# A change to a kernel

A Trainium2 kernel in Tile for eight cores. Each change is traced through the code before it is run; then its result is given, and at the end why.

## The inputs

From the reference program:

~~~python
D_MODEL = 1024
BATCH = 1
SEQ = 2048
DEPTH = 1
LRU_WIDTH = D_MODEL
LRU_BLOCKS = 16
LRU_BLOCK_W = LRU_WIDTH // LRU_BLOCKS
CONV_WIDTH = 4
LRU_C = 8.0
HEAD_DIM = 64
N_Q_HEADS = 16
N_KV_HEADS = 2
GQA_GROUP = N_Q_HEADS // N_KV_HEADS
ATTN_WIDTH = N_Q_HEADS * HEAD_DIM
KV_WIDTH = N_KV_HEADS * HEAD_DIM
WINDOW = 128
BLOCK = 128
IN_WIDTH = 2 * LRU_WIDTH + ATTN_WIDTH + 2 * KV_WIDTH
MIX_WIDTH = LRU_WIDTH + ATTN_WIDTH
D_FF = 4 * D_MODEL
EPS = 1e-6
NEG_INF = -1e30
kernel_name = "hymba_rglru_swa_sink_hybrid"
_drawn_inputs = setup_float32
def setup_float32(seed: int = 0) -> dict:
    key = jax.random.key(0)
    ks = jax.random.split(key, 24)
    f32 = jnp.float32
    def nrm(k, shape, scale):
        return jax.random.normal(k, shape, f32) * scale
    def gain(k, n):
        return jnp.ones((DEPTH, n), f32) + 0.02 * jax.random.normal(k, (DEPTH, n), f32)
    x = jax.random.normal(ks[0], (BATCH, SEQ, D_MODEL), f32)
    base = jax.random.uniform(ks[9], (DEPTH, LRU_WIDTH), f32, minval=0.9, maxval=0.999)
    s = base ** (1.0 / LRU_C)
    lru_lambda = jnp.log(s) - jnp.log1p(-s)
    return {
        "x": x,
        "norm_mix_g": gain(ks[1], D_MODEL),
        "w_in": nrm(ks[2], (DEPTH, D_MODEL, IN_WIDTH), D_MODEL ** -0.5),
        "conv_w": nrm(ks[3], (DEPTH, CONV_WIDTH, LRU_WIDTH), CONV_WIDTH ** -0.5),
        "conv_b": nrm(ks[4], (DEPTH, LRU_WIDTH), 0.02),
        "w_gate_a": nrm(ks[5], (DEPTH, LRU_BLOCKS, LRU_BLOCK_W, LRU_BLOCK_W), LRU_BLOCK_W ** -0.5),
        "b_gate_a": nrm(ks[6], (DEPTH, LRU_WIDTH), 0.02),
        "w_gate_x": nrm(ks[7], (DEPTH, LRU_BLOCKS, LRU_BLOCK_W, LRU_BLOCK_W), LRU_BLOCK_W ** -0.5),
        "b_gate_x": nrm(ks[8], (DEPTH, LRU_WIDTH), 0.02),
        "lru_lambda": lru_lambda,
        "attn_sinks": nrm(ks[10], (DEPTH, N_Q_HEADS), 0.5),
        "lru_out_g": gain(ks[11], LRU_WIDTH),
        "attn_out_g": gain(ks[12], ATTN_WIDTH),
        "w_out": nrm(ks[13], (DEPTH, MIX_WIDTH, D_MODEL), MIX_WIDTH ** -0.5),
        "norm_mlp_g": gain(ks[14], D_MODEL),
        "w_mlp_up": nrm(ks[15], (DEPTH, D_MODEL, D_FF), D_MODEL ** -0.5),
        "w_mlp_down": nrm(ks[16], (DEPTH, D_FF, D_MODEL), D_FF ** -0.5),
        "norm_final_g": jnp.ones((D_MODEL,), f32) + 0.02 * jax.random.normal(ks[17], (D_MODEL,), f32),
    }
def setup_float32(seed=0):
    import zlib
    import numpy as np
    out = dict(_drawn_inputs(seed))
    spreads = {}
    factors = {'b_gate_a': 8.0,
     'b_gate_x': 8.0,
     'attn_sinks': 8.0,
     'lru_out_g': 5.394,
     'attn_out_g': 5.409,
     'norm_mlp_g': 3.805,
     'norm_final_g': 2.88}
    for name, (base, spread) in spreads.items():
        noise = np.random.default_rng([zlib.crc32(name.encode()), seed]).standard_normal(out[name].shape)
        drawn = base * np.exp(spread * noise) if base else spread * noise
        out[name] = __import__('jax').numpy.asarray(drawn.astype(out[name].dtype))
    for name, factor in factors.items():
        out[name] = (out[name] * factor).astype(out[name].dtype)
    return out
def setup_inputs():
    return {k: jnp.asarray(v).astype(jnp.bfloat16) for k, v in setup_float32(0).items()}
~~~

## The kernel

This version passes the check below. Lines that stand in the diff are not repeated here, as marked.

~~~python
from contextlib import ExitStack
import numpy as np
import concourse.bass as bass
import concourse.tile as tile
from concourse import mybir
from concourse.libnrt import (
    PhysicalAddress,
    get_dma_mask_from_physical,
    logical_to_physical_core_id,
)
BF = mybir.dt.bfloat16
F32 = mybir.dt.float32
I32 = mybir.dt.int32
ACT = mybir.ActivationFunctionType
ALU = mybir.AluOpType
AX = mybir.AxisListType
P = 128
NEG = -1e30
NC = 8
T = 256
CH = ("core_a", "core_b", "hbm")
def input_shard_spec():
    return {}
def _table():
    t = np.zeros((NC, P, 32), np.float32)
    for r in range(NC):
        t[r, :, 0] = 1.0 if r > 0 else 0.0
        for q in range(NC):
            t[r, :, 8 + q] = 1.0 if (0 < q < r) else 0.0
            t[r, :, 16 + q] = 1.0 if (q > 0 and q >= r) else 0.0
            t[r, :, 24 + q] = 1.0 if q < r else 0.0
    return t
def kernel(tc, ins, outs):
    nc = tc.nc
    out = outs[0]
    x = ins["x"]
    V, S, G, PE = nc.vector, nc.scalar, nc.gpsimd, nc.tensor
    groups = [list(range(8))]
    def after(dependent, dependency):
        tc.add_manual_dep(
            dependent.ins, dependency.ins.name,
            mybir.DependencyInfo(mybir.DependencyClass.NoSync, mybir.DependencyReason.DATA), reason="order",
        )
    pid = nc.partition_id(engines=[mybir.EngineType.SP])
    table = nc.inline_tensor(_table(), name="core_table")
    es_ = ExitStack()
    cp = es_.enter_context(tc.tile_pool(name="const", bufs=1))
    wp = es_.enter_context(tc.tile_pool(name="w", bufs=8))
    ps = es_.enter_context(tc.tile_pool(name="ps", bufs=2, space=bass.MemoryType.PSUM))
# ... lines 50 to 56 stand in the diff
    G.affine_select(out=ident[:], in_=onesf[:], pattern=[[1, P]], compare_op=ALU.is_equal, fill=0.0, base=0, channel_multiplier=-1)
    x_sb = cp.tile([P, 3, 1024], BF, name="x_sb")
    xo = x[0, bass.ds(pid * T, T), :].rearrange("(t p) d -> p t d", p=P)
    rowg = cp.tile([8, P], BF, name="rowg")
    nc.scalar.dma_start(out=rowg[:], in_=ins["norm_mix_g"][0, :].rearrange("(j p) -> j p", p=P))
    rows = cp.tile([64, P], BF, name="rows")
    nc.scalar.dma_start(out=rows[32:64, :], in_=ins["conv_w"][0].rearrange("k (j p) -> (k j) p", p=P))
    sk = cp.tile([P, 16], BF, name="sk")
    for i, n in enumerate(["lru_lambda", "conv_b", "b_gate_a", "b_gate_x"]):
        (nc.scalar if i < 2 else nc.gpsimd).dma_start(out=rows[i * 8 : i * 8 + 8, :], in_=ins[n][0, :].rearrange("(j p) -> j p", p=P))
    nc.gpsimd.dma_start(out=sk[:], in_=ins["attn_sinks"][0:1, :].to_broadcast([P, 16]))
    for t in range(2):
        nc.sync.dma_start(out=x_sb[:, 1 + t, :], in_=xo[:, t, :])
    hrow = (pid * T + (NC * T - P)) % (NC * T)
    nc.sync.dma_start(out=x_sb[:, 0, :], in_=x[0, bass.ds(hrow, P), :])
    pt = cp.tile([P, 32], F32, name="pt")
    nc.sync.dma_start(out=pt[:], in_=table[bass.ds(pid, 1), :, :].rearrange("o p c -> p (o c)"))
    w_in, w_out, w_up, w_dn = ins["w_in"][0], ins["w_out"][0], ins["w_mlp_up"][0], ins["w_mlp_down"][0]
    w_in_r = w_in.rearrange("(k p) e -> p k e", p=P)
    def wchunk():
        return wp.tile([P, 4096], BF, name="wc")
    def load_cols(src_r, c0):
        w = wchunk()
        wv = w[:].rearrange("p (k e) -> p k e", k=8)
        nc.sync.dma_start(out=wv, in_=src_r[:, :, c0 : c0 + 512])
        return wv
    def load_rows(src, r0):
        w = wchunk()
        wv = w[:].rearrange("p (k e) -> p k e", k=4)
# ... lines 86 to 93 stand in the diff
            nc.sync.dma_start(out=gw[two * 64 : two * 64 + 64, gi, :, two * 64 : two * 64 + 64], in_=src[two])
    wkv = cp.tile([P, 8, 256], BF, name="wkv")
    wg = [load_cols(w_in_r, 1024 + i * 512) for i in range(2)]
    nc.sync.dma_start(out=wkv[:], in_=w_in_r[:, :, 3072:3328])
    wq = [load_cols(w_in_r, 2048 + i * 512) for i in range(2)]
    rows2 = cp.tile([24, P], BF, name="rows2")
    for i, n in enumerate(["lru_out_g", "attn_out_g", "norm_mlp_g"]):
# ... lines 101 to 140 stand in the diff
    up = bp.tile([P, 32, T], BF, name="up")
    upf = up[:].rearrange("p m t -> p (m t)")
    dg = upf[:, 0:4096].rearrange("p (k j c) -> p k j c", k=4, j=8)
    xl = upf[:, 4096:6168].rearrange("p (j t) -> p j t", j=8)
# ... lines 145 to 435 stand in the diff
    wd = [load_rows(w_dn, i * 4) for i in range(8)]
    orow = out[0].rearrange("(r t p) d -> t p r d", r=8, t=2)
    is0 = pid == 0
    with tc.collective(replica_groups=groups, shared_outs=[g[:] for g in gath], sems=2) as col:
        for t in range(2):
            xg = op_.tile([P, 2, 512], F32, name=f"xg{t}")
            for dh in range(2):
                ds = slice(dh * 512, dh * 512 + 512)
                pw = ps.tile([P, 512], F32, name="pj", tag="pj", bufs=3)
                for k in range(32):
                    PE.matmul(pw[:], up[:, k, t * P : (t + 1) * P], wd[k // 4][:, k % 4, ds], start=(k == 0), stop=(k == 31))
                V.tensor_tensor(out=x1[:, t, ds], in0=pw[:], in1=x1[:, t, ds], op=ALU.add)
                jk2 = op_.tile([P, 512], BF, name=f"jk2{t}{dh}")
                S.activation(out=jk2[:], in_=x1[:, t, ds], func=ACT.Square, accum_out=stats[:, 12 + t * 2 + dh : 13 + t * 2 + dh])
                if dh == 0:
                    G.tensor_tensor(out=xg[:, 0, :], in0=x1[:, t, ds], in1=gfin[:, ds], op=ALU.mult)
            c = 12 + t * 2
            V.tensor_tensor(out=stats[:, c : c + 1], in0=stats[:, c : c + 1], in1=stats[:, c + 1 : c + 2], op=ALU.add)
            rstd_of(stats[:, c : c + 1], stats[:, 16 + t : 17 + t])
            S.activation(out=ob[t][:, 0:512], in_=xg[:, 0, :], func=ACT.Copy, scale=stats[:, 16 + t : 17 + t])
            V.scalar_tensor_tensor(out=ob[t][:, 512:1024], in0=x1[:, t, 512:1024], scalar=stats[:, 16 + t : 17 + t], in1=gfin[:, 512:1024], op0=ALU.mult, op1=ALU.mult)
            for arm in tc.SwitchCoreId([mybir.EngineType.Pool], n=256):
                rank = arm.logical % 8
                if rank == 0:
                    if t == 0:
                        col.wait_entry_barrier(synchronizes=[])
                    total = 0
                    for r in range(1, 8):
                        src = logical_to_physical_core_id(arm.logical + r, arm.node_id_4)
                        total += bin(get_dma_mask_from_physical(src, int(arm) % 128)).count("1")
                    col.wait_inc(col.sems[t], total, acquire=[gath[t][:]])
                    continue
                dst = logical_to_physical_core_id(arm.logical - rank, arm.node_id_4)
                pa = PhysicalAddress.from_phys(dst, node_id=arm.node_id_4)
                col.remote_dma(
                    gath[t][:, rank, :], ob[t][:], remote_sem=col.sems[t], pid=pa.pnc, routing_id=pa.rid,
                    dma_engine_mask=get_dma_mask_from_physical(int(arm) % 128, dst),
                )
            nc.sync.dma_start(out=orow[t][:, 0, :], in_=ob[t][:], cond=is0)
            nc.sync.dma_start(out=orow[t][:, 1:8, :], in_=gath[t][:, 1:8, :], cond=is0)
    es_.close()
~~~

## The check

Each version is built for the chip and then run in the instruction-level simulator with its race detector on. The run must end, and the outputs must be finite and agree with the reference within bounds. A version can fail by a data race, a semaphore race, a deadlock, NaN or inf, wrong values, a read of memory that it has not written, or a refusal by the build. The simulator fills memory that was never written with NaN and refuses most reads of bytes that still belong to an earlier tile. Tile gives a tile its slot at its first write; tiles of one tag take their slots in the order in which the code first writes them, while other ready work may be reordered; a deadlock over slots is found when the kernel is built. The race detector takes semaphore waits and drains, with what follows from them, as order. Queue order serves between TensorE's matmuls and transposes, except in the row-tile case below; on another engine it does not order a compute instruction's write after an earlier compute instruction's read, whatever the distance. It also counts as data races, when nothing orders them, two engines on one PSUM bank and 32-partition quadrant, reads included; two matmuls from different row tiles of one tiling mode into one bank and quadrant; and two Pool instructions in which different Q7 cores both read or both write the same 16 partitions, the cores being counted from each operand's start partition. A wait on an engine's compute instruction covers its earlier compute instructions. Most reads of SBUF or PSUM bytes last written under another tensor's name are refused, padding included.

## Change 1, to the kernel above

~~~diff
--- before.py
+++ after.py
@@ -50,7 +50,9 @@
     wz = cp.tile([P, 512], BF, name="wz")
     V.memset(wz[:], 0.0)
     onesf = cp.tile([P, P], F32, name="onesf")
-    V.memset(onesf[:], 1.0)
+    G.memset(onesf[:], 1.0)
+    gw = cp.tile([P, 2, 8, P], BF, name="gw")
+    V.memset(gw[:], 0.0)
     mhalf = cp.tile([P, 2], F32, name="mhalf")
     V.memset(mhalf[:], -0.5)
     ident = cp.tile([P, P], BF, name="ident")
@@ -86,8 +88,6 @@
         nc.sync.dma_start(out=wv, in_=src[r0 * P : (r0 + 4) * P, :].rearrange("(k p) e -> p k e", p=P))
         return wv
     wx = [load_cols(w_in_r, i * 512) for i in range(2)]
-    gw = cp.tile([P, 2, 8, P], BF, name="gw")
-    G.memset(gw[:], 0.0)
     for gi, n in enumerate(["w_gate_a", "w_gate_x"]):
         src = ins[n][0].rearrange("(j two) c d -> two c j d", two=2)
         for two in range(2):
@@ -101,40 +101,24 @@
         nc.sync.dma_start(out=rows2[i * 8 : i * 8 + 8, :], in_=ins[n][0, :].rearrange("(j p) -> j p", p=P))
     gfin = cp.tile([P, 1024], BF, name="gfin")
     nc.sync.dma_start(out=gfin[:], in_=ins["norm_final_g"].rearrange("(o d) -> o d", o=1).to_broadcast([P, 1024]))
-    warm = ps.tile([P, 512], F32, name="pj", tag="pj", bufs=3)
-    for i in range(11):
-        PE.matmul(warm[:], wz[:, 0:128], wz[:], start=True, stop=True)
-    zb = cp.tile([P, P], F32, name="zb")
-    V.memset(zb[:], 0.0)
-    c1 = cp.tile([P, P], BF, name="c1")
-    G.affine_select(out=c1[:], in_=zb[:], pattern=[[-1, P]], compare_op=ALU.is_ge, fill=NEG, base=0, channel_multiplier=1)
-    mpf = cp.tile([P, P], F32, name="mpf")
-    G.affine_select(out=mpf[:], in_=onesf[:], pattern=[[1, P]], compare_op=ALU.is_gt, fill=0.0, base=0, channel_multiplier=-1)
-    mp = cp.tile([P, 2, P], I32, name="mp")
-    V.tensor_copy(out=mp[:, 1, :], in_=mpf[:])
-    V.tensor_scalar(out=mp[:, 0, :], in0=mpf[:], scalar1=pt[:, 0:1], scalar2=None, op0=ALU.mult)
+    x1 = cp.tile([P, 2, 1024], F32, name="x1")
+    stats = cp.tile([P, 24], F32, name="stats")
+    gmx = cp.tile([P, 8], F32, name="gmx")
+    pv = cp.tile([P, 64], F32, name="pv")
+    lam, cb, ba, bx = [pv[:, i * 8 : i * 8 + 8] for i in range(4)]
+    cw = pv[:, 32:64]
+    pv2 = cp.tile([P, 24], F32, name="pv2")
+    g_lru, g_att, g_mlp = [pv2[:, i * 8 : i * 8 + 8] for i in range(3)]
+    half = cp.tile([P, 2, 8], F32, name="half")
+    cc = cp.tile([P, 8], F32, name="cc")
+    sp = cp.tile([P, 8], F32, name="sp")
     tiny = cp.tile([P, 1], F32, name="tiny")
     V.memset(tiny[:], 1e-30)
     onesb = cp.tile([P, 1], BF, name="onesb")
     V.memset(onesb[:], 1.0)
-    nsk = cp.tile([P, 16], F32, name="nsk")
-    V.tensor_scalar(out=nsk[:], in0=sk[:], scalar1=-1.0, scalar2=None, op0=ALU.mult)
-    dup = cp.tile([P, 2, 2, 64], BF, name="dup")
-    for g in range(2):
-        for r in range(2):
-            V.tensor_copy(out=dup[:, g, r, :], in_=ident[:, g * 64 : g * 64 + 64])
-    identf = cp.tile([P, P], F32, name="identf")
-    V.tensor_copy(out=identf[:], in_=ident[:])
-    gmx = cp.tile([P, 8], F32, name="gmx")
-    psr = ps.tile([P, 8], BF, name="tp", tag="tp")
-    PE.transpose(psr[:], rowg[:], ident[0:8, 0:8])
-    V.tensor_copy(out=gmx[:], in_=psr[:])
-    x1 = cp.tile([P, 2, 1024], F32, name="x1")
-    stats = cp.tile([P, 24], F32, name="stats")
-    junk = cp.tile([P, 1024], BF, name="junk")
-    def rstd_of(ssq, dst, n=1024, eps=1e-6, w=1):
-        V.tensor_scalar(out=dst, in0=ssq, scalar1=1.0 / n, scalar2=eps, op0=ALU.mult, op1=ALU.add)
-        return G.tensor_tensor(out=dst, in0=dst, in1=mhalf[:, 0:w], op=ALU.pow)
+    def rstd_of(ssq, dst, n=1024, eps=1e-6):
+        G.tensor_scalar(out=dst, in0=ssq, scalar1=1.0 / n, scalar2=eps, op0=ALU.mult, op1=ALU.add)
+        return G.tensor_tensor(out=dst, in0=dst, in1=mhalf[:, 0:1], op=ALU.pow)
     bp = es_.enter_context(tc.tile_pool(name="mlp", bufs=1))
     bp2 = es_.enter_context(tc.tile_pool(name="mlp2", bufs=2))
     hmT = bp.tile([P, 8, T], BF, name="hmT")
@@ -145,291 +129,417 @@
     kd = upf[:, 6168:6936].rearrange("p (g t) -> p g t", g=2)
     kT = upf[:, 6936:7320]
     vs = upf[:, 7320:7710].rearrange("p (b s d) -> p b s d", b=3, s=2)
+    V.memset(vs[:, :, :, 64:65], 1.0)
     es2 = ExitStack()
     ap_ = es2.enter_context(tc.tile_pool(name="acts", bufs=1))
     tp2 = es2.enter_context(tc.tile_pool(name="tmp", bufs=2))
     tp3 = es2.enter_context(tc.tile_pool(name="tmp3", bufs=3))
-    hnT = ap_.tile([P, 8, 384], BF, name="hnT")
-    for t in (1, 2, 0):
+    act = lambda name, shape, dt=BF: ap_.tile(shape, dt, name=name)
+    t2k = lambda name, shape=(P, 1024): tp2.tile(list(shape), BF, name=name, tag="t2k", bufs=4)
+    pj_ = lambda shape, dt=F32: ps.tile(shape, dt, name="pj", tag="pj", bufs=3)
+    tp_ = lambda shape, dt=F32: ps.tile(shape, dt, name="tp", tag="tp", bufs=2)
+    big_ = lambda shape: ps.tile(shape, F32, name="big", tag="big", bufs=3)
+    hnT = act("hnT", [P, 8, 384])
+    xc = act("xc", [P, 8, T])
+    gel = act("gel", [P, 8, T])
+    a_ = act("a_", [P, 8, T], F32)
+    v_ = act("v_", [P, 8, T])
+    bt = act("bt", [P, 8, T])
+    gx = act("gx", [P, 8, T])
+    sta = act("sta", [P, 8], F32)
+    s1 = act("s1", [P, 8], F32)
+    st = cp.tile([P, 2, 8], F32, name="st")
+    qT = act("qT", [P, 8, T])
+    ya = act("ya", [P, 2, 1024])
+    yaT = act("yaT", [P, 8, T])
+    glx = act("glx", [P, 8, P])
+    hlast = act("hlast", [P, 8], F32)
+    order = tc.manual_schedule(engines={mybir.EngineType.PE})
+    order.__enter__()
+    warm = pj_([P, 512])
+    def warmup(n, w=512):
+        for i in range(n):
+            PE.matmul(warm[:, 0:w], wz[:, 0:128], wz[:, 0:w], start=True, stop=True)
+    warmup(11)
+    psr = tp_([P, 8], BF)
+    PE.transpose(psr[:], rowg[:], ident[0:8, 0:8])
+    V.tensor_copy(out=gmx[:], in_=psr[:])
+    warmup(3)
+    def norm_in(t):
         ssq = tp3.tile([P, 2], F32, name="ssq")
+        jk = t2k("jk")
         if t == 2:
-            V.scalar_tensor_tensor(out=junk[:], in0=x_sb[:, t, :], scalar=1.0, in1=x_sb[:, t, :], op0=ALU.mult, op1=ALU.mult, accum_out=ssq[:, 0:1])
+            V.scalar_tensor_tensor(out=jk[:], in0=x_sb[:, t, :], scalar=1.0, in1=x_sb[:, t, :], op0=ALU.mult, op1=ALU.mult, accum_out=ssq[:, 0:1])
         else:
-            jk = tp2.tile([P, 1024], BF, name="jk", tag="t2k", bufs=4)
             S.activation(out=jk[:], in_=x_sb[:, t, :], func=ACT.Square, accum_out=ssq[:, 0:1])
         rstd_of(ssq[:, 0:1], ssq[:, 1:2])
         if t == 0:
-            V.tensor_mul(out=ssq[:, 1:2], in0=ssq[:, 1:2], in1=pt[:, 0:1])
+            G.tensor_mul(out=ssq[:, 1:2], in0=ssq[:, 1:2], in1=pt[:, 0:1])
         dr = tp2.tile([P, P], BF, name="dr")
         V.tensor_scalar(out=dr[:], in0=ident[:], scalar1=ssq[:, 1:2], scalar2=None, op0=ALU.mult)
         for kh in range(2):
-            pst = ps.tile([P, 4, P], F32, name="pj", tag="pj", bufs=3)
+            pst = pj_([P, 4, P])
             for k in range(4):
-                lastx = PE.matmul(pst[:, k, :], x_sb[:, t, (kh * 4 + k) * P : (kh * 4 + k + 1) * P], dr[:], start=True, stop=True)
-            V.tensor_tensor(
-                out=hnT[:, kh * 4 : kh * 4 + 4, t * P : (t + 1) * P], in0=pst[:],
-                in1=gmx[:, kh * 4 : kh * 4 + 4].unsqueeze(2).to_broadcast([P, 4, P]), op=ALU.mult,
-            )
-    pv = cp.tile([P, 64], F32, name="pv")
-    ps_rows = ps.tile([P, 64], BF, name="tp", tag="tp")
-    after(PE.transpose(ps_rows[:], rows[:], ident[0:64, 0:64]), lastx)
+                PE.matmul(pst[:, k, :], x_sb[:, t, (kh * 4 + k) * P : (kh * 4 + k + 1) * P], dr[:], start=True, stop=True)
+            if t != 1 and kh == 1:
+                for k in range(4):
+                    S.activation(out=hnT[:, 4 + k, t * P : (t + 1) * P], in_=pst[:, k, :], func=ACT.Copy, scale=gmx[:, 4 + k : 5 + k])
+            else:
+                V.tensor_tensor(
+                    out=hnT[:, kh * 4 : kh * 4 + 4, t * P : (t + 1) * P], in0=pst[:],
+                    in1=gmx[:, kh * 4 : kh * 4 + 4].unsqueeze(2).to_broadcast([P, 4, P]), op=ALU.mult,
+                )
+    norm_in(1)
+    ps_rows = tp_([P, 64], BF)
+    PE.transpose(ps_rows[:], rows[:], ident[0:64, 0:64])
     V.tensor_copy(out=pv[:], in_=ps_rows[:])
-    lam, cb, ba, bx = [pv[:, i * 8 : i * 8 + 8] for i in range(4)]
-    cw = pv[:, 32:64]
-    pv2 = cp.tile([P, 24], F32, name="pv2")
-    g_lru, g_att, g_mlp = [pv2[:, i * 8 : i * 8 + 8] for i in range(3)]
-    half = cp.tile([P, 2, 8], F32, name="half")
+    norm_in(2)
+    norm_in(0)
     V.tensor_scalar(out=half[:].rearrange("p a j -> p (a j)"), in0=pv[:, 16:32], scalar1=0.5, scalar2=None, op0=ALU.mult)
-    cc = cp.tile([P, 8], F32, name="cc")
-    sp = cp.tile([P, 8], F32, name="sp")
     softp = S.activation(out=sp[:], in_=lam, func=ACT.Softplus, scale=-1.0)
     V.tensor_scalar(out=cc[:], in0=sp[:], scalar1=-4.0, scalar2=None, op0=ALU.mult)
     for kk in range(4):
-        (V if kk < 2 else G).tensor_tensor(
+        (V if kk == 3 else G).tensor_tensor(
             out=dg[:, kk], in0=ident[:].unsqueeze(1).to_broadcast([P, 8, P]),
             in1=cw[:, kk * 8 : kk * 8 + 8].unsqueeze(2).to_broadcast([P, 8, P]), op=ALU.mult,
         )
-    xc = ap_.tile([P, 8, T], BF, name="xc")
-    gel = ap_.tile([P, 8, T], BF, name="gel")
-    V.memset(vs[:, :, :, 64:65], 1.0)
-    a_ = ap_.tile([P, 8, T], F32, name="a_")
-    v_ = ap_.tile([P, 8, T], BF, name="v_")
-    bt = ap_.tile([P, 8, T], BF, name="bt")
-    gx = ap_.tile([P, 8, T], BF, name="gx")
-    sta = ap_.tile([P, 8], F32, name="sta")
+    def xproj(m):
+        pj = pj_([P, 259])
+        for k in range(8):
+            PE.matmul(pj[:], wx[m // 4][:, k, (m % 4) * P : (m % 4 + 1) * P], hnT[:, k, 125:384], start=(k == 0), stop=(k == 7))
+        S.copy(out=xl[:, m, :], in_=pj[:])
+    def conv(m):
+        pcv = tp_([P, T])
+        for kk in range(4):
+            PE.matmul(pcv[:], dg[:, kk, m, :], xl[:, m, kk : kk + 256], start=(kk == 0), stop=(kk == 3))
+        V.tensor_scalar(out=xc[:, m, :], in0=pcv[:], scalar1=cb[:, m : m + 1], scalar2=None, op0=ALU.add)
+    gt = {}
     gate_acts = []
-    for j2 in range(4):
-        jr = slice(j2 * 2, j2 * 2 + 2)
-        for m in (j2 * 2, j2 * 2 + 1):
-            pj = ps.tile([P, 259], F32, name="pj", tag="pj", bufs=3)
-            for k in range(8):
-                PE.matmul(pj[:], wx[m // 4][:, k, (m % 4) * P : (m % 4 + 1) * P], hnT[:, k, 125:384], start=(k == 0), stop=(k == 7))
-            S.copy(out=xl[:, m, :], in_=pj[:])
-            pcv = ps.tile([P, T], F32, name="tp", tag="tp")
-            for kk in range(4):
-                PE.matmul(pcv[:], dg[:, kk, m, :], xl[:, m, kk : kk + 256], start=(kk == 0), stop=(kk == 3))
-            V.tensor_scalar(out=xc[:, m, :], in0=pcv[:], scalar1=cb[:, m : m + 1], scalar2=None, op0=ALU.add)
-        ta = tp2.tile([P, 2, T], F32, name="ta")
-        tx = tp2.tile([P, 2, T], BF, name="tx")
-        th = tp2.tile([P, 2, T], F32, name="th")
-        for jj in range(2):
-            j = j2 * 2 + jj
-            pg = ps.tile([P, 2, T], F32, name="big", tag="big", bufs=3)
-            for gi in range(2):
-                PE.matmul(pg[:, gi, :], gw[:, gi, j, :], xc[:, j, :], start=True, stop=True)
-            gate_acts.append(S.activation(out=ta[:, jj, :], in_=pg[:, 0, :], func=ACT.Tanh, scale=0.5, bias=half[:, 0, j : j + 1], accum_out=sta[:, j : j + 1]))
-            S.activation(out=tx[:, jj, :], in_=pg[:, 1, :], func=ACT.Tanh, scale=0.5, bias=half[:, 1, j : j + 1])
-            G.tensor_scalar(out=ta[:, jj, :], in0=ta[:, jj, :], scalar1=1.0, scalar2=cc[:, j : j + 1], op0=ALU.add, op1=ALU.mult)
+    def gates(j):
+        jj = j % 2
+        if jj == 0:
+            gt[0] = (tp2.tile([P, 2, T], F32, name="ta"), tp2.tile([P, 2, T], BF, name="tx"), tp2.tile([P, 2, T], F32, name="th"))
+        ta, tx, th = gt[0]
+        pg = big_([P, 2, T])
+        for gi in range(2):
+            PE.matmul(pg[:, gi, :], gw[:, gi, j, :], xc[:, j, :], start=True, stop=True)
+        gate_acts.append(S.activation(out=ta[:, jj, :], in_=pg[:, 0, :], func=ACT.Tanh, scale=0.5, bias=half[:, 0, j : j + 1], accum_out=sta[:, j : j + 1]))
+        after(gate_acts[-1], softp)
+        after(S.activation(out=tx[:, jj, :], in_=pg[:, 1, :], func=ACT.Tanh, scale=0.5, bias=half[:, 1, j : j + 1]), softp)
+        G.tensor_scalar(out=ta[:, jj, :], in0=ta[:, jj, :], scalar1=1.0, scalar2=cc[:, j : j + 1], op0=ALU.add, op1=ALU.mult)
+        if jj == 0:
+            return
+        jr = slice(j - 1, j + 1)
         S.activation(out=a_[:, jr, :], in_=ta[:], func=ACT.Exp)
         gate_acts.append(S.activation(out=th[:], in_=ta[:], func=ACT.Tanh, scale=-1.0))
-        u = ta
-        G.tensor_tensor(out=u[:], in0=a_[:, jr, :], in1=a_[:, jr, :], op=ALU.mult)
-        V.scalar_tensor_tensor(out=v_[:, jr, :], in0=u[:], scalar=1.0, in1=th[:], op0=ALU.add, op1=ALU.mult)
+        G.tensor_tensor(out=ta[:], in0=a_[:, jr, :], in1=a_[:, jr, :], op=ALU.mult)
+        V.scalar_tensor_tensor(out=v_[:, jr, :], in0=ta[:], scalar=1.0, in1=th[:], op0=ALU.add, op1=ALU.mult)
         V.scalar_tensor_tensor(out=gx[:, jr, :], in0=tx[:], scalar=1.0, in1=xc[:, jr, :], op0=ALU.add, op1=ALU.mult)
-    s1 = ap_.tile([P, 8], F32, name="s1")
-    st = cp.tile([P, 2, 8], F32, name="st")
+    gelus = []
+    def gproj(m2):
+        pj = pj_([P, 2, T])
+        for mm in range(2):
+            m = m2 * 2 + mm
+            for k in range(8):
+                PE.matmul(pj[:, mm, :], wg[m // 4][:, k, (m % 4) * P : (m % 4 + 1) * P], hnT[:, k, 128:384], start=(k == 0), stop=(k == 7))
+        gelus.append(S.activation(out=gel[:, m2 * 2 : m2 * 2 + 2, :], in_=pj[:], func=ACT.Gelu_apprx_tanh))
+        return gelus[-1]
+    def kvproj():
+        pk = big_([P, 384])
+        for k in range(8):
+            PE.matmul(pk[:], wkv[:, k, 0:128], hnT[:, k, :], start=(k == 0), stop=(k == 7))
+        S.copy(out=kT, in_=pk[:])
+        pvv = big_([P, 3, P])
+        for b in range(3):
+            for k in range(8):
+                PE.matmul(pvv[:, b, :], hnT[:, k, b * P : (b + 1) * P], wkv[:, k, 128:256], start=(k == 0), stop=(k == 7))
+        S.copy(out=vs[:, :, :, 0:64], in_=pvv[:].rearrange("p b (s d) -> p b s d", s=2))
+    def kdup():
+        for g in range(2):
+            pk2 = big_([P, 384])
+            PE.matmul(pk2[:], dup[:, g, :, :].rearrange("p a b -> p (a b)"), kT, start=True, stop=True)
+            V.tensor_copy(out=kd[:, g, :], in_=pk2[:])
+    def qproj(m2):
+        pj = pj_([P, 2, T])
+        for mm in range(2):
+            m = m2 * 2 + mm
+            for k in range(8):
+                PE.matmul(pj[:, mm, :], wq[m // 4][:, k, (m % 4) * P : (m % 4 + 1) * P], hnT[:, k, 128:384], start=(k == 0), stop=(k == 7))
+        S.activation(out=qT[:, m2 * 2 : m2 * 2 + 2, :], in_=pj[:], func=ACT.Copy, scale=0.125)
+    for m in range(10):
+        if m < 8:
+            xproj(m)
+        if 1 <= m < 9:
+            conv(m - 1)
+        if m >= 2:
+            gates(m - 2)
+        if m == 4:
+            zb = cp.tile([P, P], F32, name="zb")
+            G.memset(zb[:], 0.0)
+            c1 = cp.tile([P, P], BF, name="c1")
+            G.affine_select(out=c1[:], in_=zb[:], pattern=[[-1, P]], compare_op=ALU.is_ge, fill=NEG, base=0, channel_multiplier=1)
+            mpf = cp.tile([P, P], F32, name="mpf")
+            G.affine_select(out=mpf[:], in_=onesf[:], pattern=[[1, P]], compare_op=ALU.is_gt, fill=0.0, base=0, channel_multiplier=-1)
+            mp = cp.tile([P, 2, P], I32, name="mp")
+            V.tensor_copy(out=mp[:, 1, :], in_=mpf[:])
+            V.tensor_scalar(out=mp[:, 0, :], in0=mpf[:], scalar1=pt[:, 0:1], scalar2=None, op0=ALU.mult)
+            nsk = cp.tile([P, 16], F32, name="nsk")
+            V.tensor_scalar(out=nsk[:], in0=sk[:], scalar1=-1.0, scalar2=None, op0=ALU.mult)
+            dup = cp.tile([P, 2, 2, 64], BF, name="dup")
+            for g in range(2):
+                G.tensor_copy(out=dup[:, g], in_=ident[:, g * 64 : g * 64 + 64].unsqueeze(1).to_broadcast([P, 2, 64]))
+            identf = cp.tile([P, P], F32, name="identf")
+            G.tensor_copy(out=identf[:], in_=ident[:])
+        if m == 8:
+            gproj(0)
+        if m == 9:
+            gproj(1)
     V.scalar_tensor_tensor(out=s1[:], in0=sta[:], scalar=float(T), in1=cc[:], op0=ALU.add, op1=ALU.mult)
-    after(gate_acts[0], softp)
     aend = S.activation(out=st[:, 0, :], in_=s1[:], func=ACT.Exp)
-    sq = v_
     sqs = []
     for hh in range(2):
         hs = slice(hh * 4, hh * 4 + 4)
-        q_ = S.activation(out=sq[:, hs, :], in_=v_[:, hs, :], func=ACT.Sqrt, scale=0.25, bias=tiny[:])
+        q_ = S.activation(out=v_[:, hs, :], in_=v_[:, hs, :], func=ACT.Sqrt, scale=0.25, bias=tiny[:])
         after(q_, aend)
         sqs.append(q_)
-        V.tensor_mul(out=bt[:, hs, :], in0=sq[:, hs, :], in1=gx[:, hs, :])
+        V.tensor_mul(out=bt[:, hs, :], in0=v_[:, hs, :], in1=gx[:, hs, :])
         for j in range(hh * 4, hh * 4 + 4):
             hl = tp2.tile([P, T], F32, name="hl")
             V.tensor_tensor_scan(out=hl[:], data0=a_[:, j, :], data1=bt[:, j, :], initial=0.0, op0=ALU.mult, op1=ALU.add)
             G.tensor_copy(out=st[:, 1, j : j + 1], in_=hl[:, T - 1 : T])
-    pst = ps.tile([16, P], F32, name="tp", tag="tp")
-    PE.transpose(pst[:], st[:].rearrange("p a j -> p (a j)"), identf[:])
-    st16 = cp.tile([16, P], F32, name="st16")
-    V.tensor_copy(out=st16[:], in_=pst[:])
-    every = cp.tile([16, 8, P], F32, name="every")
-    with tc.collective(replica_groups=groups, shared_outs=[every[:]], sems=1) as col:
-        inc = col.remote_dma_broadcast_einops(every[:], st16[:], remote_sem=col.sems[0], repeat="R p f -> S p R f")
-        col.wait_inc(col.sems[0], inc, acquire=[every[:]])
-    for m2 in range(4):
-        pj = ps.tile([P, 2, T], F32, name="pj", tag="pj", bufs=3)
-        for mm in range(2):
-            m = m2 * 2 + mm
-            for k in range(8):
-                PE.matmul(pj[:, mm, :], wg[m // 4][:, k, (m % 4) * P : (m % 4 + 1) * P], hnT[:, k, 128:384], start=(k == 0), stop=(k == 7))
-        ge = S.activation(out=gel[:, m2 * 2 : m2 * 2 + 2, :], in_=pj[:], func=ACT.Gelu_apprx_tanh)
-        after(ge, sqs[-1])
-    qT = ap_.tile([P, 8, T], BF, name="qT")
-    V.memset(vs[:, :, :, 64:65], 1.0)
-    def qproj(m2):
-        pj = ps.tile([P, 2, T], F32, name="pj", tag="pj", bufs=3)
-        for mm in range(2):
-            m = m2 * 2 + mm
-            for k in range(8):
-                PE.matmul(pj[:, mm, :], wq[m // 4][:, k, (m % 4) * P : (m % 4 + 1) * P], hnT[:, k, 128:384], start=(k == 0), stop=(k == 7))
-        V.tensor_scalar(out=qT[:, m2 * 2 : m2 * 2 + 2, :], in0=pj[:], scalar1=0.125, scalar2=None, op0=ALU.mult)
-    pk = ps.tile([P, 384], F32, name="pj", tag="pj", bufs=3)
-    for k in range(8):
-        PE.matmul(pk[:], wkv[:, k, 0:128], hnT[:, k, :], start=(k == 0), stop=(k == 7))
-    S.copy(out=kT, in_=pk[:])
-    pvv = ps.tile([P, 3, P], F32, name="pj", tag="pj", bufs=3)
-    for b in range(3):
-        for k in range(8):
-            PE.matmul(pvv[:, b, :], hnT[:, k, b * P : (b + 1) * P], wkv[:, k, 128:256], start=(k == 0), stop=(k == 7))
-    S.copy(out=vs[:, :, :, 0:64], in_=pvv[:].rearrange("p b (s d) -> p b s d", s=2))
-    for g in range(2):
-        pk2 = ps.tile([P, 384], F32, name="pj", tag="pj", bufs=3)
-        PE.matmul(pk2[:], dup[:, g, :, :].rearrange("p a b -> p (a b)"), kT, start=True, stop=True)
-        S.copy(out=kd[:, g, :], in_=pk2[:])
-    for m2 in range(4):
-        qproj(m2)
-    ps_rows2 = ps.tile([P, 24], BF, name="tp", tag="tp")
+    gproj(2)
+    kvproj()
+    kdup()
+    gproj(3)
+    for g_ in gelus:
+        for q_ in sqs:
+            after(g_, q_)
+    ps_rows2 = tp_([P, 24], BF)
     PE.transpose(ps_rows2[:], rows2[:], ident[0:24, 0:24])
     V.tensor_copy(out=pv2[:], in_=ps_rows2[:])
-    glx = ap_.tile([P, 8, P], BF, name="glx")
     G.tensor_copy(out=glx[:], in_=g_lru.unsqueeze(2).to_broadcast([P, 8, P]))
-    ya = ap_.tile([P, 2, 1024], BF, name="ya")
-    yaT = ap_.tile([P, 8, T], BF, name="yaT")
+    wo_l = [load_rows(w_out, i * 4) for i in range(2)]
+    wo_a = [load_rows(w_out, 8 + i * 4) for i in range(2)]
+    every = cp.tile([16, 8, P], F32, name="every")
+    def carry_out():
+        pst = tp_([16, P])
+        PE.transpose(pst[:], st[:].rearrange("p a j -> p (a j)"), identf[:])
+        st16 = cp.tile([16, P], F32, name="st16")
+        V.tensor_copy(out=st16[:], in_=pst[:])
+        with tc.collective(replica_groups=groups, shared_outs=[every[:]], sems=1) as col:
+            inc = col.remote_dma_broadcast_einops(every[:], st16[:], remote_sem=col.sems[0], repeat="R p f -> S p R f")
+            col.wait_inc(col.sems[0], inc, acquire=[every[:]])
+    cA = cp.tile([P, 8, 8], F32, name="cA")
+    cH = cp.tile([P, 8, 8], F32, name="cH")
+    cO = cp.tile([P, 8, 8], F32, name="cO")
+    def carry_in():
+        pev = tp_([P, 8, 2, 8])
+        for r in range(8):
+            PE.transpose(pev[:, r, :, :].rearrange("p a j -> p (a j)"), every[:, r, :], identf[0:16, 0:16])
+        ev = pev[:].rearrange("p r a j -> p a j r")
+        bc = lambda c0: pt[:, c0 : c0 + 8].unsqueeze(1).to_broadcast([P, 8, 8])
+        V.tensor_tensor(out=cA[:], in0=ev[:, 0], in1=bc(8), op=ALU.mult)
+        V.tensor_tensor(out=cA[:], in0=cA[:], in1=bc(16), op=ALU.add)
+        V.tensor_tensor(out=cH[:], in0=ev[:, 1], in1=bc(24), op=ALU.mult)
+        fl = lambda a: a[:].rearrange("p j r -> p (j r)")
+        V.tensor_tensor_scan(out=fl(cO), data0=fl(cA), data1=fl(cH), initial=0.0, op0=ALU.mult, op1=ALU.add)
     nskv = nsk[:].rearrange("p (c j s) -> p c s j", s=2, c=4)
-    exps = {0: [], 1: []}
-    def attention(b):
-        for c in range(4):
-            mx = tp3.tile([P, 3, 2, 2], F32, name="mx")
-            pr = tp3.tile([P, 4, P], BF, name="pr")
-            for s in range(2):
-                nm, es = mx[:, 0, s, :], mx[:, 1, s, :]
-                Sg = ps.tile([P, 2, 2, P], F32, name="big", tag="big", bufs=3)
-                for jj in range(2):
-                    PE.matmul(
-                        Sg[:, jj, :, :].rearrange("p w k -> p (w k)"),
-                        qT[s * 64 : (s + 1) * 64, c * 2 + jj, b * P : (b + 1) * P],
-                        kd[s * 64 : (s + 1) * 64, c // 2, b * P : b * P + 256],
-                        start=(jj == 0), stop=False, skip_group_check=True,
-                    )
+    at = {}
+    def scores(n):
+        b, c = n // 4, n % 4
+        mx = tp3.tile([P, 3, 2, 2], F32, name="mx")
+        pr = tp3.tile([P, 4, P], BF, name="pr")
+        at[n] = [mx, pr]
+        for s in range(2):
+            nm = mx[:, 0, s, :]
+            Sg = big_([P, 2, 2, P])
+            for jj in range(2):
                 PE.matmul(
-                    Sg[:, :, 1, :], ident[:], c1[:].unsqueeze(1).to_broadcast([P, 2, P]),
-                    start=False, stop=True, skip_group_check=True,
+                    Sg[:, jj, :, :].rearrange("p w k -> p (w k)"),
+                    qT[s * 64 : (s + 1) * 64, c * 2 + jj, b * P : (b + 1) * P],
+                    kd[s * 64 : (s + 1) * 64, c // 2, b * P : b * P + 256],
+                    start=(jj == 0), stop=False, skip_group_check=True,
                 )
-                V.copy_predicated(Sg[:, :, 1, :], mp[:, b, :].unsqueeze(1).to_broadcast([P, 2, P]), Sg[:, :, 0, :])
-                V.tensor_reduce(out=nm, in_=Sg[:, :, 1, :], axis=AX.X, op=ALU.max, negate=True)
-                V.tensor_tensor(out=nm, in0=nm, in1=nskv[:, c, s], op=ALU.min)
-                for jj in range(2):
-                    exps[b].append(S.activation(out=pr[:, s * 2 + jj, :], in_=Sg[:, jj, 1, :], func=ACT.Exp, bias=nm[:, jj : jj + 1]))
-            nm, es, rd = [mx[:, i, :, :].rearrange("p s j -> p (s j)") for i in range(3)]
-            V.tensor_tensor(out=mx[:, 1, :, :], in0=mx[:, 0, :, :], in1=nskv[:, c], op=ALU.subtract)
-            exps[b].append(S.activation(out=es, in_=es, func=ACT.Exp))
-            ptp = ps.tile([P, 4, P], BF, name="tp", tag="tp")
-            for i in range(4):
-                PE.transpose(ptp[:, i, :], pr[:, i, :], ident[:])
-            pT = tp3.tile([P, 4, P], BF, name="pT")
-            S.copy(out=pT[:], in_=ptp[:])
-            pc = tp3.tile([P, 4, P], BF, name="pc")
-            pp = tp3.tile([P, 4, P], BF, name="pp")
-            G.affine_select(out=pp[:], in_=pT[:], pattern=[[0, 4], [-1, P]], compare_op=ALU.is_gt, fill=0.0, base=0, channel_multiplier=1)
-            G.affine_select(out=pc[:], in_=pT[:], pattern=[[0, 4], [1, P]], compare_op=ALU.is_ge, fill=0.0, base=0, channel_multiplier=-1)
-            po = ps.tile([P, 4, 65], F32, name="tp", tag="tp")
-            for i in range(4):
-                PE.matmul(po[:, i, :], pp[:, i, :], vs[:, b, c // 2, :], start=True, stop=False)
-                PE.matmul(po[:, i, :], pc[:, i, :], vs[:, b + 1, c // 2, :], start=False, stop=True)
-            V.tensor_tensor(out=rd, in0=po[:, :, 64], in1=es, op=ALU.add)
-            V.reciprocal(out=rd, in_=rd)
-            yv = ya[:, b, :].rearrange("p (c j s d) -> p c s j d", s=2, c=4, j=2)
-            V.tensor_tensor(
-                out=yv[:, c], in0=po[:, :, 0:64].rearrange("p (s j) d -> p s j d", s=2),
-                in1=mx[:, 2, :, :].unsqueeze(3).to_broadcast([P, 2, 2, 64]), op=ALU.mult,
+            PE.matmul(
+                Sg[:, :, 1, :], ident[:], c1[:].unsqueeze(1).to_broadcast([P, 2, P]),
+                start=False, stop=True, skip_group_check=True,
             )
-        jk = tp2.tile([P, 1024], BF, name="jk", tag="t2k", bufs=4)
+            V.copy_predicated(Sg[:, :, 1, :], mp[:, b, :].unsqueeze(1).to_broadcast([P, 2, P]), Sg[:, :, 0, :])
+            V.tensor_reduce(out=nm, in_=Sg[:, :, 1, :], axis=AX.X, op=ALU.max, negate=True)
+            V.tensor_tensor(out=nm, in0=nm, in1=nskv[:, c, s], op=ALU.min)
+            for jj in range(2):
+                after(S.activation(out=pr[:, s * 2 + jj, :], in_=Sg[:, jj, 1, :], func=ACT.Exp, bias=nm[:, jj : jj + 1]), gelus[-1])
+        V.tensor_tensor(out=mx[:, 1, :, :], in0=mx[:, 0, :, :], in1=nskv[:, c], op=ALU.subtract)
+        es = mx[:, 1, :, :].rearrange("p s j -> p (s j)")
+        after(S.activation(out=es, in_=es, func=ACT.Exp), gelus[-1])
+    def probs(n):
+        mx, pr = at[n]
+        ptp = tp_([P, 4, P], BF)
+        for i in range(4):
+            PE.transpose(ptp[:, i, :], pr[:, i, :], ident[:])
+        pT = tp3.tile([P, 4, P], BF, name="pT")
+        S.copy(out=pT[:], in_=ptp[:])
+        pc = tp3.tile([P, 4, P], BF, name="pc")
+        pp = tp3.tile([P, 4, P], BF, name="pp")
+        G.affine_select(out=pp[:], in_=pT[:], pattern=[[0, 4], [-1, P]], compare_op=ALU.is_gt, fill=0.0, base=0, channel_multiplier=1)
+        G.affine_select(out=pc[:], in_=pT[:], pattern=[[0, 4], [1, P]], compare_op=ALU.is_ge, fill=0.0, base=0, channel_multiplier=-1)
+        at[n] += [pc, pp]
+    def pvmul(n):
+        b, c = n // 4, n % 4
+        mx, pr, pc, pp = at[n]
+        es, rd = [mx[:, i, :, :].rearrange("p s j -> p (s j)") for i in (1, 2)]
+        po = tp_([P, 4, 65])
+        for i in range(4):
+            PE.matmul(po[:, i, :], pp[:, i, :], vs[:, b, c // 2, :], start=True, stop=False)
+            PE.matmul(po[:, i, :], pc[:, i, :], vs[:, b + 1, c // 2, :], start=False, stop=True)
+        V.tensor_tensor(out=rd, in0=po[:, :, 64], in1=es, op=ALU.add)
+        V.reciprocal(out=rd, in_=rd)
+        yv = ya[:, b, :].rearrange("p (c j s d) -> p c s j d", s=2, c=4, j=2)
+        V.tensor_tensor(
+            out=yv[:, c], in0=po[:, :, 0:64].rearrange("p (s j) d -> p s j d", s=2),
+            in1=mx[:, 2, :, :].unsqueeze(3).to_broadcast([P, 2, 2, 64]), op=ALU.mult,
+        )
+    def attn_t(b):
+        jk = t2k("jk")
         S.activation(out=jk[:], in_=ya[:, b, :], func=ACT.Square, accum_out=stats[:, b : b + 1])
-        pst = ps.tile([P, 8, P], BF, name="tp", tag="tp")
+        pst = tp_([P, 8, P], BF)
         for k in range(8):
             PE.transpose(pst[:, k, :], ya[:, b, k * P : (k + 1) * P], ident[:])
         V.tensor_tensor(
             out=yaT[:, :, b * P : (b + 1) * P], in0=pst[:], in1=g_att.unsqueeze(2).to_broadcast([P, 8, P]), op=ALU.mult
         )
         rstd_of(stats[:, b : b + 1], stats[:, 2 + b : 3 + b])
-    attention(0)
-    after(exps[0][0], ge)
-    wo_l = [load_rows(w_out, i * 4) for i in range(2)]
-    wo_a = [load_rows(w_out, 8 + i * 4) for i in range(2)]
-    def wout(t, yT, w, rcol, base):
-        for dh in range(2):
-            ds = slice(dh * 512, dh * 512 + 512)
-            pw = ps.tile([P, 512], F32, name="pj", tag="pj", bufs=3)
-            for k in range(8):
-                PE.matmul(pw[:], yT(k, t), w[k // 4][:, k % 4, ds], start=(k == 0), stop=(k == 7))
-            V.scalar_tensor_tensor(out=x1[:, t, ds], in0=pw[:], scalar=stats[:, rcol + t : rcol + t + 1], in1=base(t)[:, ds], op0=ALU.mult, op1=ALU.add)
-    pev = ps.tile([P, 8, 2, 8], F32, name="tp", tag="tp")
-    for r in range(8):
-        PE.transpose(pev[:, r, :, :].rearrange("p a j -> p (a j)"), every[:, r, :], identf[0:16, 0:16])
-    ev = pev[:].rearrange("p r a j -> p a j r")
-    cA = cp.tile([P, 8, 8], F32, name="cA")
-    cH = cp.tile([P, 8, 8], F32, name="cH")
-    cO = cp.tile([P, 8, 8], F32, name="cO")
-    bc = lambda c0: pt[:, c0 : c0 + 8].unsqueeze(1).to_broadcast([P, 8, 8])
-    V.tensor_tensor(out=cA[:], in0=ev[:, 0], in1=bc(8), op=ALU.mult)
-    V.tensor_tensor(out=cA[:], in0=cA[:], in1=bc(16), op=ALU.add)
-    V.tensor_tensor(out=cH[:], in0=ev[:, 1], in1=bc(24), op=ALU.mult)
-    fl = lambda a: a[:].rearrange("p j r -> p (j r)")
-    V.tensor_tensor_scan(out=fl(cO), data0=fl(cA), data1=fl(cH), initial=0.0, op0=ALU.mult, op1=ALU.add)
     yg = [hnT[:, :, t * P : (t + 1) * P] for t in range(2)]
     hh_ = [gx[:, :, t * P : (t + 1) * P] for t in range(2)]
-    hlast = ap_.tile([P, 8], F32, name="hlast")
-    for t in range(2):
+    ylru = {}
+    def scan2(t):
         tsl = slice(t * P, (t + 1) * P)
         for j in range(8):
             init = cO[:, j, 7:8] if t == 0 else hlast[:, j : j + 1]
             V.tensor_tensor_scan(out=hh_[t][:, j, :], data0=a_[:, j, tsl], data1=bt[:, j, tsl], initial=init, op0=ALU.mult, op1=ALU.add)
         if t == 0:
             V.tensor_copy(out=hlast[:], in_=hh_[0][:, :, P - 1])
-        y = tp2.tile([P, 8, P], BF, name="y", tag="t2k", bufs=4)
-        ysq = tp2.tile([P, 8, P], BF, name="ysq", tag="t2k", bufs=4)
+        y = t2k("y", (P, 8, P))
+        ysq = t2k("ysq", (P, 8, P))
+        ylru[t] = ysq
         V.tensor_mul(out=y[:], in0=hh_[t], in1=gel[:, :, tsl])
+        V.tensor_mul(out=yg[t], in0=y[:], in1=glx[:])
         S.activation(out=ysq[:], in_=y[:], func=ACT.Square)
-        V.tensor_mul(out=yg[t], in0=y[:], in1=glx[:])
-        psl = ps.tile([P, 1], F32, name="tp", tag="tp")
+    def ssq_lru(t):
+        psl = tp_([P, 1])
         for j in range(8):
-            PE.matmul(psl[:], ysq[:, j, :], onesb[:], start=(j == 0), stop=(j == 7))
+            PE.matmul(psl[:], ylru[t][:, j, :], onesb[:], start=(j == 0), stop=(j == 7))
         V.tensor_copy(out=stats[:, 4 + t : 5 + t], in_=psl[:])
         rstd_of(stats[:, 4 + t : 5 + t], stats[:, 6 + t : 7 + t])
-        wout(t, lambda k, t: yg[t][:, k, :], wo_l, 6, lambda t: x_sb[:, 1 + t, :])
-    def attn_out(t):
-        tsl = slice(t * P, (t + 1) * P)
-        wout(t, lambda k, t: yaT[:, k, t * P : (t + 1) * P], wo_a, 2, lambda t: x1[:, t, :])
-        x1b = tp2.tile([P, 1024], BF, name="x1b", tag="t2k", bufs=4)
-        G.tensor_copy(out=x1b[:], in_=x1[:, t, :])
-        jk = tp2.tile([P, 1024], BF, name="jk", tag="t2k", bufs=4)
-        S.activation(out=jk[:], in_=x1[:, t, :], func=ACT.Square, accum_out=stats[:, 8 + t : 9 + t])
-        rstd_of(stats[:, 8 + t : 9 + t], stats[:, 10 + t : 11 + t])
+    def wout(t, dh, lru):
+        ds = slice(dh * 512, dh * 512 + 512)
+        first = lru
+        pw = pj_([P, 512])
+        for k in range(8):
+            if lru:
+                PE.matmul(pw[:], yg[t][:, k, :], wo_l[k // 4][:, k % 4, ds], start=(k == 0), stop=(k == 7))
+            else:
+                PE.matmul(pw[:], yaT[:, k, t * P : (t + 1) * P], wo_a[k // 4][:, k % 4, ds], start=(k == 0), stop=(k == 7))
+        rc = (6 if lru else 2) + t
+        base = x_sb[:, 1 + t, ds] if first else x1[:, t, ds]
+        V.scalar_tensor_tensor(out=x1[:, t, ds], in0=pw[:], scalar=stats[:, rc : rc + 1], in1=base, op0=ALU.mult, op1=ALU.add)
+    mn = {}
+    def norm_mlp(t):
+        x1b = t2k("x1b")
+        jk = t2k("jk")
+        for dh in range(2):
+            ds = slice(dh * 512, dh * 512 + 512)
+            S.activation(out=jk[:, ds], in_=x1[:, t, ds], func=ACT.Square, accum_out=stats[:, 8 + t * 2 + dh : 9 + t * 2 + dh])
+            G.tensor_copy(out=x1b[:, ds], in_=x1[:, t, ds])
+        c = 8 + 2 * t
+        G.tensor_tensor(out=stats[:, c : c + 1], in0=stats[:, c : c + 1], in1=stats[:, c + 1 : c + 2], op=ALU.add)
+        rstd_of(stats[:, c : c + 1], stats[:, c + 1 : c + 2])
         dr = tp2.tile([P, P], BF, name="dr")
-        V.tensor_scalar(out=dr[:], in0=ident[:], scalar1=stats[:, 10 + t : 11 + t], scalar2=None, op0=ALU.mult)
+        V.tensor_scalar(out=dr[:], in0=ident[:], scalar1=stats[:, c + 1 : c + 2], scalar2=None, op0=ALU.mult)
+        mn[t] = (x1b, dr)
+    def mlp_t(t):
+        x1b, dr = mn[t]
         for kh in range(2):
-            pst = ps.tile([P, 4, P], F32, name="pj", tag="pj", bufs=3)
+            pst = pj_([P, 4, P])
             for k in range(4):
                 PE.matmul(pst[:, k, :], x1b[:, (kh * 4 + k) * P : (kh * 4 + k + 1) * P], dr[:], start=True, stop=True)
             V.tensor_tensor(
-                out=hmT[:, kh * 4 : kh * 4 + 4, tsl], in0=pst[:],
+                out=hmT[:, kh * 4 : kh * 4 + 4, t * P : (t + 1) * P], in0=pst[:],
                 in1=g_mlp[:, kh * 4 : kh * 4 + 4].unsqueeze(2).to_broadcast([P, 4, P]), op=ALU.mult,
             )
-    attn_out(0)
-    attention(1)
-    attn_out(1)
-    es2.close()
     w_up_r = w_up.rearrange("(k p) e -> p k e", p=P)
-    wu = [load_cols(w_up_r, i * 512) for i in range(4)]
+    wu = []
     def upmm(ms, tsl, n):
-        pj = ps.tile([P, len(ms), n], F32, name="pj", tag="pj", bufs=3)
+        pj = pj_([P, len(ms), n])
         for i, m in enumerate(ms):
             for k in range(8):
                 PE.matmul(pj[:, i, :], wu[m // 4][:, k, (m % 4) * P : (m % 4 + 1) * P], hmT[:, k, tsl], start=(k == 0), stop=(k == 7))
         rl = bp2.tile([P, len(ms), n], BF, name="rl")
         S.activation(out=rl[:], in_=pj[:], func=ACT.Relu)
         V.tensor_mul(out=up[:, ms[0] : ms[-1] + 1, tsl], in0=rl[:], in1=rl[:])
-    for t in range(2):
-        for m4 in range(4):
-            upmm([m4 * 4 + i for i in range(4)], slice(t * P, (t + 1) * P), P)
+    def up4(t, m4):
+        upmm([m4 * 4 + i for i in range(4)], slice(t * P, (t + 1) * P), P)
+    qproj(0)
+    carry_out()
+    scores(0)
+    qproj(1)
+    scores(1)
+    probs(0)
+    qproj(2)
+    wu += [load_cols(w_up_r, i * 512) for i in range(2)]
+    scores(2)
+    probs(1)
+    pvmul(0)
+    qproj(3)
+    wu += [load_cols(w_up_r, i * 512) for i in range(2, 4)]
+    carry_in()
+    scan2(0)
+    scores(3)
+    probs(2)
+    pvmul(1)
+    scores(4)
+    probs(3)
+    pvmul(2)
+    wout(0, 0, True)
+    ssq_lru(0)
+    scan2(1)
+    scores(5)
+    probs(4)
+    pvmul(3)
+    wout(0, 1, True)
+    scores(6)
+    attn_t(0)
+    probs(5)
+    pvmul(4)
+    scores(7)
+    wout(0, 0, False)
+    probs(6)
+    pvmul(5)
+    wout(0, 1, False)
+    norm_mlp(0)
+    probs(7)
+    pvmul(6)
+    wout(1, 0, True)
+    ssq_lru(1)
+    pvmul(7)
+    wout(1, 1, True)
+    mlp_t(0)
+    attn_t(1)
+    up4(0, 0)
+    up4(0, 1)
+    wout(1, 0, False)
+    wout(1, 1, False)
+    norm_mlp(1)
+    up4(0, 2)
+    up4(0, 3)
+    mlp_t(1)
+    es2.close()
+    for m4 in range(4):
+        up4(1, m4)
     wu += [load_cols(w_up_r, i * 512) for i in range(4, 8)]
     for m2 in range(8, 16):
         upmm([m2 * 2, m2 * 2 + 1], slice(0, T), T)
+    order.__exit__(None, None, None)
     op_ = es_.enter_context(tc.tile_pool(name="outp", bufs=1, reuse_waits="tile"))
     gath = [op_.tile([P, 8, 1024], BF, name=f"gath{t}") for t in range(2)]
     ob = [op_.tile([P, 1024], BF, name=f"ob{t}") for t in range(2)]
~~~

### Trace

1. The diff, in order.
- Hunk 1: `onesf` is filled by Pool; `gw` and its zeroing move up to VectorE.
- Hunk 2: the old `gw` creation goes; the four diagonal-block DMAs stay.
- Hunk 3: `x1`, `stats`, `gmx`, `pv`, `pv2`, `half`, `cc`, `sp` are created early. `junk` goes. The masks, `nsk`, `dup` and `identf` move into a loop at `m == 4`. `rstd_of` becomes two Pool instructions.
- Hunk 4, setup: the ones column of `vs` is set early, and a PE manual schedule is opened. Tags are pj (3), tp (2), big (3) and t2k (4).
- Hunk 4, body: norm, conv, gate and projection work becomes functions. Ordering edges tie gelus to sqrts and score exps to the last gelu. Attention is split into `scores`, `probs`, `pvmul`, `attn_t`.
- Hunk 4, tail: `scan2`, `ssq_lru`, `wout`, `norm_mlp`, `mlp_t` and `up4` are called in a hand-written interleaving. `stats` columns 8 to 11 get new meanings.

2. `gw` and `onesf`. `V.memset(gw[:], 0.0)` precedes the DMAs that write the diagonal blocks, a tracked write-after-write on the same tile. `ident` is made by Pool from `onesf`, also from Pool, through a tracked dependency; both start at partition 0. This closes.

3. PSUM space. Three pj, two tp and three big banks make 8, the whole of PSUM. The largest tiles are `[P, 4, P]` F32 and `[P, 8, P]` BF, each 2048 bytes, one bank. This closes.

4. Legality of new Pool operands. `rstd_of` reads `ssq` or `stats`, `G.tensor_mul` reads `ssq` and `pt`, `G.tensor_copy` reads `ident` or `x1`: all SBUF. The Trainium skill's PSUM page bars Pool from PSUM, and no new Pool call names a PSUM tile. In `norm_in`, ScalarE reads `pst` after all four matmuls in code order, so the bank accesses are serialized. This closes.

5. Do the gelu edges deadlock with the pj slots? The PE order at the end of the loop is `gproj(0)` at m=8, `gates(7)` then `gproj(1)` at m=9, then `gproj(2)`, `kvproj`, `kdup`, `gproj(3)`. Three gproj tiles fill pj, and the fourth waits for gelu 0. That waits for the sqrts, which wait for `aend`, which needs `sta` from `gates(7)`. `gates(7)` is ahead of `gproj(3)` on PE and uses big, so the chain ends. The edge itself runs from an instruction traced earlier to one traced later, but no data path leads back from gelu to sqrt.

6. Weight slots. wx, wg, wq and wo_l take 8 chunks. wo_a reuses wx after `xproj(7)`. wu 0 and 1 reuse wg after `gproj(3)`; wu 2 and 3 reuse wq after `qproj(3)`. wu 4 to 7 reuse wo_l and wo_a after `wout(1, 1, False)`. Each release stands earlier in PE order. This closes.

7. Attention slots, with `mx` at three buffers. `scores(0)`, `scores(1)`, `scores(2)` fill them, and `scores(3)` comes after `pvmul(0)`. `scores(5)` needs `pvmul(2)`, which precedes it; `scores(7)` needs `pvmul(4)`, which also precedes it. `pr` is released by `probs`, and `pp` and `pc` by `pvmul`, at most two ahead. This closes.

8. t2k, four slots: three norm `jk`, then y0, ysq0, y1, ysq1, `jk` of `attn_t(0)`, the MLP pair of `norm_mlp(0)`, `jk` of `attn_t(1)`, then the MLP pair of `norm_mlp(1)`. ysq0 is released by `ssq_lru(0)` and ysq1 by `ssq_lru(1)`, both before the tiles that need those slots. This closes.

9. Aliases. `yg` overlays `hnT` columns 0 to 255; the last `hnT` reader, `qproj(3)`, is called before `scan2(0)`. `up4` with m 0 to 15 writes flat 0 to 4095 of `up`, which is `dg`, long consumed. `kd`, `kT` and `vs` lie above 6168 and are overwritten only at m≥16, after `pvmul(7)`.

10. Carry. `carry_out` stands before `carry_in` on PE. Each core's send reads only `st16`, so the Pool wait on arrivals has no local PE predecessor that comes later. This closes.

11. New order of `stats` accesses. Column by column, who writes before the read?
- `wout` reads `scalar=stats[:, rc : rc + 1]` with `rc = (6 if lru else 2) + t`.
- Column 6 is written only in `ssq_lru(0)`, by `rstd_of(stats[:, 4 + t : 5 + t], stats[:, 6 + t : 7 + t])`. Column 7 is written only in `ssq_lru(1)`.
- Columns 2 and 3 come from `attn_t(0)` and `attn_t(1)`.

The call list reads `pvmul(2)`, `wout(0, 0, True)`, `ssq_lru(0)`, `scan2(1)`. With t=0, dh=0, lru=True, rc is 6. The VectorE instruction is issued inside `wout`, not deferred, so its read of `stats[:, 6:7]` is traced before the write in `ssq_lru(0)`.

12. Is there an earlier write of column 6? `stats` is created by `cp.tile([P, 24], F32, name="stats")` with no memset. `norm_in` accumulates into `ssq`, not `stats`. `attn_t(0)` is called after `scores(6)`, later still, and `norm_mlp` and the final norm are later again. So before `wout(0, 0, True)` nothing has written any column of `stats`.

13. Could the scheduler place the write first? Dependencies follow trace order: the pow into column 6 is a write after that read and must wait for it. The manual PE order also puts the `wout` matmuls ahead of the `psl` matmuls that feed column 6. No schedule supplies the value.

14. The same for the others. `wout(0, 1, True)` follows `ssq_lru(0)`, so column 6 is good there. `wout(1, 0, True)` precedes `ssq_lru(1)`, so column 7 is also read unwritten. `wout(0, 0, False)` and `wout(0, 1, False)` follow `attn_t(0)`; `wout(1, 0, False)` and `wout(1, 1, False)` follow `attn_t(1)`. Columns 8 to 11 in `norm_mlp` are written before they are read: for t=1, 10 and 11 are accumulated, 10 takes the sum, 11 the rstd. Column 12 starts the final norm, so there is no overlap.

15. Weighing. Slots, banks, weights and ordering edges close. The read of `stats[:, 6:7]` in `wout(0, 0, True)` before any write is certain on every schedule and is met before the twin at column 7. It multiplies `pw` by never-written memory, which the simulator holds as NaN; since the tile has no writer at that point, the read may even be stopped while building. The forecast is a refused read of unwritten memory, with NaN in `x1` as the same fault seen later.

Verdict before the run: it reads memory that it has not written, or goes out of bounds (chance of passing: 3 in 100).

### Result

The version read memory that it had not written, or went out of bounds.

~~~text
concourse.bass_interp.WorkerFailure: Worker process crashed during simulation: 1 (exit code 1), 2 (exit code 1), 3 (exit code 1), 4 (exit code 1), 5 (exit code 1), 6 (exit code 1), 7 (exit code 1), 8 (exit code 1)
Worker 1 raised RuntimeError: Attempt to read data for sbuf tensor stats_157 (id: 26) accessed memory that's uninitialized
(The other workers' errors are in this exception's `raised`, and on stderr.)
~~~

## Trying a fix

Steps 11 to 14 found it: `wout(0, 0, True)` reads `stats[:, 6:7]` before `ssq_lru(0)` writes it, which is the message's uninitialized read of `stats_157`, and column 7 repeats the slip at `wout(1, 0, True)`. Each `ssq_lru` has to precede its first `wout`.

~~~diff
--- before.py
+++ after.py
@@ -501,6 +501,6 @@
     probs(3)
     pvmul(2)
+    ssq_lru(0)
     wout(0, 0, True)
-    ssq_lru(0)
     scan2(1)
     scores(5)
@@ -520,6 +520,6 @@
     probs(7)
     pvmul(6)
+    ssq_lru(1)
     wout(1, 0, True)
-    ssq_lru(1)
     pvmul(7)
     wout(1, 1, True)
~~~

Columns 6 and 7 now receive their pow before either dependent `wout` reads them. `psl` takes a tp slot and `pw` a pj slot, so the order within each tag is unchanged. `ysq` depends only on the preceding `scan2`, so the new PE order closes no cycle. All other `stats` reads follow writes. The remaining risk is a fault later in the run that the crash hid, such as a race in the new interleaving. Chance of passing: 82 in 100.

The patched version passed the check.

The run confirms both swaps together; neither was tested alone, and the patched version was not run on a chip. It cures the fault for both columns. What it gives up is an overlap: only the VectorE read in `wout` needs the scale, but the manual PE order now also holds that call's matmuls, which read `yg[t]`, behind the `psl` matmuls that wait for `ysq`. The split and the interleaving remain.

## Why change 1 failed

The deciding rule is that Tile orders accesses as the code traces them, so a write traced after a read cannot supply it. The refusal of bytes with no earlier write is the simulator's. Before the change, each `t` ran `rstd_of(...)` ahead of `wout(t, ...)`, which protected the same read. A chip would be harmed too: the code shows that the scale would be whatever bytes lay in `stats` (not run).

The trace in hindsight. Step 11 decided it, with steps 12 and 13 closing the ways out. Step 14's second fault, column 7 in `wout(1, 0, True)`, is real by the code, though the run stopped before showing it; the patched version does not have it.

Step 5 is false in "runs from an instruction traced earlier to one traced later": `gelus[0]` and `gelus[1]` are traced before the sqrts, `gelus[2]` and `gelus[3]` after, so no single direction holds for all four.

Step 10 is false in "the Pool wait on arrivals": `col.wait_inc(col.sems[0], inc, acquire=[every[:]])` executes nothing and holds no engine. Later accesses to `every`, here the transposes in `carry_in`, wait for the count.

The result settles step 15's doubt: the build went through and the simulation refused the read.

To carry over. When a fused block is split into functions called in a hand-written interleaving, list for each scratch column the call that writes it and check that it is traced before the call whose instruction reads it.
